# Start-up load order on the sync queue: constants, input, first adaLN blocks and NSA input projection weights

A Trainium2 kernel in raw Bass, reviewed for correctness before it was run.

## The reference

~~~python
import jax
import jax.numpy as jnp
from jax import lax
import numpy as np
D_MODEL = 1024
BATCH = 1
SEQ = 512
DEPTH = 2
N_MIXERS = 2
EPS = 1e-6
NEG = -1e30
BIG = 1e9
ROPE_THETA = 500000.0
NSA_HEADS = 16
NSA_KV_GROUPS = 2
NSA_HEADS_PER_GROUP = NSA_HEADS // NSA_KV_GROUPS
HEAD_DIM = D_MODEL // NSA_HEADS
ROT_DIM = HEAD_DIM // 4
CMP_BLOCK = 32
CMP_STRIDE = 16
CMP_HIDDEN = 256
SEL_BLOCK = 64
SEL_TOPN = 8
WINDOW = 512
NSA_Q_BLOCK = 64
NSA_BRANCHES = 3
NSA_Q_COLS = NSA_HEADS * HEAD_DIM
NSA_KV_COLS = NSA_KV_GROUPS * HEAD_DIM
NSA_GATE_COLS = NSA_BRANCHES * NSA_HEADS
NSA_IN_COLS = NSA_Q_COLS + 2 * NSA_BRANCHES * NSA_KV_COLS + NSA_GATE_COLS
MLSTM_HEADS = 4
MLSTM_V_DIM = D_MODEL // MLSTM_HEADS
MLSTM_QK_DIM = MLSTM_V_DIM // 2
MLSTM_CHUNK = 64
GATE_SOFTCAP = 15.0
MLSTM_IN_COLS = 2 * MLSTM_HEADS * MLSTM_QK_DIM + 2 * MLSTM_HEADS * MLSTM_V_DIM + 2 * MLSTM_HEADS
N_EXPERTS = 32
N_GROUPS = 4
EXPERTS_PER_GROUP = N_EXPERTS // N_GROUPS
TOP_K = 2
D_EXPERT = 512
MOE_BLOCK = 128
kernel_name = 'hybrid_nsa_mlstm_grouped_moe_adaln'
def rms_norm(x, gain):
    xf = x.astype(jnp.float32)
    y = xf * lax.rsqrt(jnp.mean(xf * xf, axis=-1, keepdims=True) + EPS)
    return (y * gain.astype(jnp.float32)).astype(x.dtype)
def softcap(a):
    return GATE_SOFTCAP * jnp.tanh(a / GATE_SOFTCAP)
def partial_rope(x, pos):
    half = ROT_DIM // 2
    inv_freq = ROPE_THETA ** (-jnp.arange(half, dtype=jnp.float32) / half)
    ang = pos.astype(jnp.float32)[:, None] * inv_freq[None, :]
    cos = jnp.cos(ang)[:, None, :]
    sin = jnp.sin(ang)[:, None, :]
    xr = x[..., :ROT_DIM].astype(jnp.float32)
    x1, x2 = xr[..., :half], xr[..., half:]
    rot = jnp.concatenate([x1 * cos - x2 * sin, x2 * cos + x1 * sin], axis=-1).astype(x.dtype)
    return jnp.concatenate([rot, x[..., ROT_DIM:]], axis=-1)
def split_cols(a, sizes):
    return jnp.split(a, np.cumsum(sizes)[:-1].tolist(), axis=-1)
def to_group_major(a):
    return jnp.transpose(a, (0, 2, 1, 3))
def nsa_compress(a, pe, w1, b1, w2, b2):
    B, S, G, dh = a.shape
    nc = (S - CMP_BLOCK) // CMP_STRIDE + 1
    idx = np.arange(nc)[:, None] * CMP_STRIDE + np.arange(CMP_BLOCK)[None, :]
    blocks = a[:, idx] + pe[None, None, :, None, :]
    blocks = blocks.transpose(0, 1, 3, 2, 4).reshape(B, nc, G, CMP_BLOCK * dh)
    return jax.nn.gelu(blocks @ w1 + b1) @ w2 + b2
def nsa_mixer(h, w_in, w_out, q_gain, k_gain, cmp_pe, cmp_w1, cmp_b1, cmp_w2, cmp_b2):
    B, S, _ = h.shape
    G, R, dh, QB = NSA_KV_GROUPS, NSA_HEADS_PER_GROUP, HEAD_DIM, NSA_Q_BLOCK
    f32 = jnp.float32
    pos = jnp.arange(S, dtype=jnp.int32)
    q, kc, vc, ks, vs, kw, vw, gates = split_cols(h @ w_in, [NSA_Q_COLS] + [NSA_KV_COLS] * 6 + [NSA_GATE_COLS])
    q = partial_rope(rms_norm(q.reshape(B, S, NSA_HEADS, dh), q_gain), pos)
    ks = partial_rope(rms_norm(ks.reshape(B, S, G, dh), k_gain[1]), pos)
    kw = partial_rope(rms_norm(kw.reshape(B, S, G, dh), k_gain[2]), pos)
    kc = nsa_compress(kc.reshape(B, S, G, dh), cmp_pe[0], cmp_w1[0], cmp_b1[0], cmp_w2[0], cmp_b2[0])
    vc = nsa_compress(vc.reshape(B, S, G, dh), cmp_pe[1], cmp_w1[1], cmp_b1[1], cmp_w2[1], cmp_b2[1])
    nc = kc.shape[1]
    cmp_pos = jnp.arange(nc, dtype=jnp.int32) * CMP_STRIDE + (CMP_BLOCK - 1)
    kc = to_group_major(partial_rope(rms_norm(kc, k_gain[0]), cmp_pos))
    vc = to_group_major(vc)
    ns = S // SEL_BLOCK
    ks_blk = to_group_major(ks).reshape(B, G, ns, SEL_BLOCK, dh)
    vs_blk = to_group_major(vs.reshape(B, S, G, dh)).reshape(B, G, ns, SEL_BLOCK, dh)
    pad = ((0, 0), (0, 0), (WINDOW, 0), (0, 0))
    kw_pad = jnp.pad(to_group_major(kw), pad)
    vw_pad = jnp.pad(to_group_major(vw.reshape(B, S, G, dh)), pad)
    r, u = SEL_BLOCK // CMP_STRIDE, CMP_BLOCK // CMP_STRIDE
    c_idx = (r * np.arange(ns)[:, None, None] + np.arange(r)[None, :, None] + np.arange(u)[None, None, :]).reshape(ns, -1)
    cmp_to_sel = jnp.asarray((c_idx[:, :, None] == np.arange(nc)[None, None, :]).sum(1).T.astype(np.float32))
    n_top = min(SEL_TOPN, ns)
    scale = HEAD_DIM ** -0.5
    blk = jnp.arange(ns, dtype=jnp.int32)
    bi = jnp.arange(B)[:, None, None, None]
    gi = jnp.arange(G)[None, :, None, None]
    def attend_block(args):
        qb, gb, s0 = args
        t = s0 + jnp.arange(QB, dtype=jnp.int32)
        sc = jnp.einsum('bgrqd,bgcd->bgrqc', qb, kc).astype(f32) * scale
        valid_c = cmp_pos[None, :] <= t[:, None]
        p_c = jnp.where(valid_c, jax.nn.softmax(jnp.where(valid_c, sc, NEG), axis=-1), 0.0)
        o_c = jnp.einsum('bgrqc,bgcd->bgrqd', p_c.astype(vc.dtype), vc)
        imp = jnp.einsum('bgrqc,cj->bgqj', p_c, cmp_to_sel)
        cur = t // SEL_BLOCK
        forced = (blk[None, :] == 0) | (blk[None, :] == cur[:, None]) | (blk[None, :] == cur[:, None] - 1)
        allowed = blk[None, :] <= cur[:, None]
        imp = jnp.where(allowed, jnp.where(forced, BIG, imp), -BIG)
        _, sel = lax.top_k(imp, n_top)
        k_g = ks_blk[bi, gi, sel].reshape(B, G, QB, n_top * SEL_BLOCK, dh)
        v_g = vs_blk[bi, gi, sel].reshape(B, G, QB, n_top * SEL_BLOCK, dh)
        kpos = (sel[..., None] * SEL_BLOCK + jnp.arange(SEL_BLOCK, dtype=jnp.int32)).reshape(B, G, QB, n_top * SEL_BLOCK)
        valid_s = kpos[:, :, None] <= t[:, None]
        ss = jnp.einsum('bgrqd,bgqkd->bgrqk', qb, k_g).astype(f32) * scale
        p_s = jax.nn.softmax(jnp.where(valid_s, ss, NEG), axis=-1)
        o_s = jnp.einsum('bgrqk,bgqkd->bgrqd', p_s.astype(v_g.dtype), v_g)
        kwb = lax.dynamic_slice_in_dim(kw_pad, s0, WINDOW + QB, axis=2)
        vwb = lax.dynamic_slice_in_dim(vw_pad, s0, WINDOW + QB, axis=2)
        wpos = s0 - WINDOW + jnp.arange(WINDOW + QB, dtype=jnp.int32)
        valid_w = (wpos[None, :] <= t[:, None]) & (wpos[None, :] > t[:, None] - WINDOW) & (wpos[None, :] >= 0)
        sw = jnp.einsum('bgrqd,bgkd->bgrqk', qb, kwb).astype(f32) * scale
        p_w = jax.nn.softmax(jnp.where(valid_w, sw, NEG), axis=-1)
        o_w = jnp.einsum('bgrqk,bgkd->bgrqd', p_w.astype(vwb.dtype), vwb)
        return gb[:, 0][..., None] * o_c + gb[:, 1][..., None] * o_s + gb[:, 2][..., None] * o_w
    nq = S // QB
    q_blocks = q.reshape(B, nq, QB, G, R, dh).transpose(1, 0, 3, 4, 2, 5)
    g_blocks = jax.nn.sigmoid(gates).reshape(B, nq, QB, NSA_BRANCHES, G, R).transpose(1, 0, 3, 4, 5, 2)
    starts = jnp.arange(nq, dtype=jnp.int32) * QB
    o = lax.map(attend_block, (q_blocks, g_blocks, starts))
    o = o.transpose(1, 0, 4, 2, 3, 5).reshape(B, S, NSA_Q_COLS)
    return o @ w_out
def mlstm_mixer(h, w_in, w_out, b_igate, b_fgate, norm_gain):
    B, S, _ = h.shape
    NH, dqk, dv, L = MLSTM_HEADS, MLSTM_QK_DIM, MLSTM_V_DIM, MLSTM_CHUNK
    f32 = jnp.float32
    q, k, v, o, ig, fg = split_cols(h @ w_in, [NH * dqk, NH * dqk, NH * dv, NH * dv, NH, NH])
    def to_heads(a, d):
        return a.reshape(B, S, NH, d).transpose(0, 2, 1, 3).astype(f32)
    q = to_heads(q, dqk)
    k = to_heads(k, dqk) * (dqk ** -0.5)
    v = to_heads(v, dv)
    li = softcap(ig.astype(f32) + b_igate.astype(f32)).transpose(0, 2, 1)
    lf = jax.nn.log_sigmoid(softcap(fg.astype(f32) + b_fgate.astype(f32))).transpose(0, 2, 1)
    nch = S // L
    def to_chunks(a):
        return jnp.moveaxis(a.reshape(B, NH, nch, L, *a.shape[3:]), 2, 0)
    causal = np.tril(np.ones((L, L), dtype=bool))
    def step(carry, xs):
        C, n, m = carry
        qc, kc, vc, lic, lfc = xs
        b = jnp.cumsum(lfc, axis=-1)
        D = jnp.where(causal, b[..., :, None] - b[..., None, :] + lic[..., None, :], NEG)
        m_inter = b + m[..., None]
        m_t = jnp.maximum(m_inter, D.max(-1))
        A = jnp.exp(D - m_t[..., None]) * jnp.einsum('bhqd,bhkd->bhqk', qc, kc)
        inter = jnp.exp(m_inter - m_t)
        num = jnp.einsum('bhqk,bhkv->bhqv', A, vc) + inter[..., None] * jnp.einsum('bhqd,bhdv->bhqv', qc, C)
        den = A.sum(-1) + inter * jnp.einsum('bhqd,bhd->bhq', qc, n)
        h_out = num / jnp.maximum(jnp.abs(den), jnp.exp(-m_t))[..., None]
        m_new = m_t[..., -1]
        w = jnp.exp(b[..., -1:] - b + lic - m_new[..., None])
        decay = jnp.exp(m_inter[..., -1] - m_new)
        C_new = decay[..., None, None] * C + jnp.einsum('bhs,bhsd,bhsv->bhdv', w, kc, vc)
        n_new = decay[..., None] * n + jnp.einsum('bhs,bhsd->bhd', w, kc)
        return (C_new, n_new, m_new), h_out
    init = (jnp.zeros((B, NH, dqk, dv), f32), jnp.zeros((B, NH, dqk), f32), jnp.zeros((B, NH), f32))
    _, hs = lax.scan(step, init, (to_chunks(q), to_chunks(k), to_chunks(v), to_chunks(li), to_chunks(lf)))
    hs = jnp.moveaxis(hs, 0, 2).reshape(B, NH, S, dv).transpose(0, 2, 1, 3)
    hs = rms_norm(hs, norm_gain).reshape(B, S, NH * dv).astype(h.dtype)
    return (jax.nn.sigmoid(o) * hs) @ w_out
def moe_ffn(h, router_w, router_b, w_gate, w_up, w_down):
    B, S, D = h.shape
    T = B * S
    f32 = jnp.float32
    xf = h.reshape(T, D)
    affinity = jax.nn.sigmoid(xf.astype(f32) @ router_w.astype(f32))
    choice = (affinity + router_b.astype(f32)).reshape(T, N_GROUPS, EXPERTS_PER_GROUP)
    group_score = lax.top_k(choice, TOP_K)[0].sum(-1)
    group = jnp.argmax(group_score, axis=-1).astype(jnp.int32)
    in_group = jnp.take_along_axis(choice, group[:, None, None], axis=1)[:, 0]
    _, local = lax.top_k(in_group, TOP_K)
    expert = group[:, None] * EXPERTS_PER_GROUP + local
    aff = jnp.take_along_axis(affinity, expert, axis=1)
    weight = (aff / aff.sum(-1, keepdims=True)).astype(h.dtype)
    A = T * TOP_K
    e_flat = expert.reshape(A)
    tok_flat = jnp.repeat(jnp.arange(T, dtype=jnp.int32), TOP_K)
    w_flat = weight.reshape(A)
    order = jnp.argsort(e_flat)
    e_s, tok_s, w_s = e_flat[order], tok_flat[order], w_flat[order]
    counts = jax.ops.segment_sum(jnp.ones((A,), jnp.int32), e_flat, num_segments=N_EXPERTS)
    starts = jnp.cumsum(counts) - counts
    padded = (counts + MOE_BLOCK - 1) // MOE_BLOCK * MOE_BLOCK
    p_ends = jnp.cumsum(padded)
    p_starts = p_ends - padded
    dest = p_starts[e_s] + (jnp.arange(A, dtype=jnp.int32) - starts[e_s])
    nb = -(-A // MOE_BLOCK) + N_EXPERTS
    P = nb * MOE_BLOCK
    buf_tok = jnp.full((P,), T, jnp.int32).at[dest].set(tok_s)
    buf_w = jnp.zeros((P,), h.dtype).at[dest].set(w_s)
    block_start = jnp.arange(nb, dtype=jnp.int32) * MOE_BLOCK
    block_expert = jnp.minimum(jnp.searchsorted(p_ends, block_start, side='right'), N_EXPERTS - 1).astype(jnp.int32)
    x_pad = jnp.concatenate([xf, jnp.zeros((1, D), h.dtype)], axis=0)
    def expert_block(args):
        e, toks, ws = args
        xb = x_pad[toks]
        hid = jax.nn.silu(xb @ w_gate[e]) * (xb @ w_up[e])
        return (hid @ w_down[e]) * ws[:, None]
    out = lax.map(expert_block, (block_expert, buf_tok.reshape(nb, MOE_BLOCK), buf_w.reshape(nb, MOE_BLOCK)))
    y = jnp.zeros((T + 1, D), h.dtype).at[buf_tok].add(out.reshape(P, D))
    return y[:T].reshape(B, S, D)
def setup_inputs(seed: int = 0) -> dict:
    key = jax.random.key(seed)
    ks = jax.random.split(key, 32)
    D = D_MODEL
    n_nsa = (DEPTH + 1) // 2
    n_ml = DEPTH // 2
    def nrm(k, shape, s):
        return jax.random.normal(k, shape, jnp.float32) * s
    return {
        'x': nrm(ks[0], (BATCH, SEQ, D), 1.0),
        'c': nrm(ks[1], (BATCH, D), 1.0),
        'ada_w': nrm(ks[2], (DEPTH, D, 6 * D), 0.5 * D ** -0.5),
        'ada_b': nrm(ks[3], (DEPTH, 6 * D), 0.02),
        'norm_mix_gain': 1.0 + nrm(ks[4], (DEPTH, D), 0.05),
        'norm_ffn_gain': 1.0 + nrm(ks[5], (DEPTH, D), 0.05),
        'nsa_w_in': nrm(ks[6], (n_nsa, D, NSA_IN_COLS), D ** -0.5),
        'nsa_w_out': nrm(ks[7], (n_nsa, NSA_Q_COLS, D), NSA_Q_COLS ** -0.5),
        'nsa_q_gain': 1.0 + nrm(ks[8], (n_nsa, HEAD_DIM), 0.05),
        'nsa_k_gain': 1.0 + nrm(ks[9], (n_nsa, NSA_BRANCHES, HEAD_DIM), 0.05),
        'nsa_cmp_pe': nrm(ks[10], (n_nsa, 2, CMP_BLOCK, HEAD_DIM), 0.1),
        'nsa_cmp_w1': nrm(ks[11], (n_nsa, 2, CMP_BLOCK * HEAD_DIM, CMP_HIDDEN), (CMP_BLOCK * HEAD_DIM) ** -0.5),
        'nsa_cmp_b1': nrm(ks[12], (n_nsa, 2, CMP_HIDDEN), 0.02),
        'nsa_cmp_w2': nrm(ks[13], (n_nsa, 2, CMP_HIDDEN, HEAD_DIM), CMP_HIDDEN ** -0.5),
        'nsa_cmp_b2': nrm(ks[14], (n_nsa, 2, HEAD_DIM), 0.02),
        'mlstm_w_in': nrm(ks[15], (n_ml, D, MLSTM_IN_COLS), D ** -0.5),
        'mlstm_b_igate': nrm(ks[16], (n_ml, MLSTM_HEADS), 0.1),
        'mlstm_b_fgate': 3.0 + nrm(ks[17], (n_ml, MLSTM_HEADS), 0.5),
        'mlstm_norm_gain': 1.0 + nrm(ks[18], (n_ml, MLSTM_HEADS, MLSTM_V_DIM), 0.05),
        'mlstm_w_out': nrm(ks[19], (n_ml, MLSTM_HEADS * MLSTM_V_DIM, D), (MLSTM_HEADS * MLSTM_V_DIM) ** -0.5),
        'router_w': nrm(ks[20], (D, N_EXPERTS), D ** -0.5),
        'router_b': nrm(ks[21], (N_EXPERTS,), 0.01),
        'moe_w_gate': nrm(ks[22], (DEPTH, N_EXPERTS, D, D_EXPERT), D ** -0.5),
        'moe_w_up': nrm(ks[23], (DEPTH, N_EXPERTS, D, D_EXPERT), D ** -0.5),
        'moe_w_down': nrm(ks[24], (DEPTH, N_EXPERTS, D_EXPERT, D), D_EXPERT ** -0.5),
    }
def reference(x, c, ada_w, ada_b, norm_mix_gain, norm_ffn_gain,
              nsa_w_in, nsa_w_out, nsa_q_gain, nsa_k_gain, nsa_cmp_pe, nsa_cmp_w1, nsa_cmp_b1, nsa_cmp_w2, nsa_cmp_b2,
              mlstm_w_in, mlstm_b_igate, mlstm_b_fgate, mlstm_norm_gain, mlstm_w_out,
              router_w, router_b, moe_w_gate, moe_w_up, moe_w_down):
    cond = jax.nn.silu(c)
    for i in range(DEPTH):
        mod = cond @ ada_w[i] + ada_b[i]
        sh_m, sc_m, g_m, sh_f, sc_f, g_f = jnp.split(mod[:, None, :], 6, axis=-1)
        hm = rms_norm(x, norm_mix_gain[i]) * (1.0 + sc_m) + sh_m
        j = i // N_MIXERS
        if i % N_MIXERS == 0:
            y = nsa_mixer(hm, nsa_w_in[j], nsa_w_out[j], nsa_q_gain[j], nsa_k_gain[j], nsa_cmp_pe[j],
                          nsa_cmp_w1[j], nsa_cmp_b1[j], nsa_cmp_w2[j], nsa_cmp_b2[j])
        else:
            y = mlstm_mixer(hm, mlstm_w_in[j], mlstm_w_out[j], mlstm_b_igate[j], mlstm_b_fgate[j], mlstm_norm_gain[j])
        x = x + g_m * y
        hf = rms_norm(x, norm_ffn_gain[i]) * (1.0 + sc_f) + sh_f
        x = x + g_f * moe_ffn(hf, router_w, router_b, moe_w_gate[i], moe_w_up[i], moe_w_down[i])
    return x
_drawn_inputs = setup_inputs
def setup_inputs(seed=0):
    import zlib
    import numpy as np
    out = dict(_drawn_inputs(seed))
    spreads = {}
    factors = {'nsa_q_gain': 3.897,
     'nsa_k_gain': 4.57,
     'nsa_cmp_b1': 8.0,
     'nsa_cmp_b2': 2.906,
     'mlstm_b_igate': 64.0,
     'mlstm_norm_gain': 2.914}
    for name, (base, spread) in spreads.items():
        noise = np.random.default_rng([zlib.crc32(name.encode()), seed]).standard_normal(out[name].shape)
        drawn = base * np.exp(spread * noise) if base else spread * noise
        out[name] = jnp.asarray(drawn.astype(out[name].dtype))
    for name, factor in factors.items():
        out[name] = (out[name] * factor).astype(out[name].dtype)
    return out
~~~

## The kernel before

This version passed the check below.

Parts that the change does not touch are left out, as marked.

~~~python
from contextlib import ExitStack
import concourse.bass as bass
from concourse import mybir
F32 = mybir.dt.float32
I32 = mybir.dt.int32
ALU = mybir.AluOpType
ACT = mybir.ActivationFunctionType
AX = mybir.AxisListType.X
P = 128
SEQ, D = 512, 1024
NT, KD = SEQ // P, D // P
LAYERS = 2
EPS = 1e-6
NEG = -1e30
HEADS, GROUPS, DH = 16, 2, 64
PAIRS = HEADS // 2
ROT = DH // 4
HALF = ROT // 2
CMP_BLOCK, CMP_STRIDE, CMP_HIDDEN = 32, 16, 256
NCMP = (SEQ - CMP_BLOCK) // CMP_STRIDE + 1
NC = 32
CMP_CHUNKS = CMP_BLOCK * DH // P
SEL_BLOCK, SEL_TOPN, WINDOW = 64, 8, 512
assert SEQ // SEL_BLOCK <= SEL_TOPN and WINDOW >= SEQ and NCMP < NC
NSA_COLS = HEADS * DH + 6 * GROUPS * DH + 3 * HEADS
SCALE = DH ** -0.5
MH, DQK, DV = 4, 128, 256
SOFTCAP = 15.0
EXPERTS, EGROUPS, EPG, DE = 32, 4, 8, 512
SLOTS = 128
OVERFLOW = 7
NB = EXPERTS + OVERFLOW + 1
NOBODY = SEQ
ADA_COLS = 6 * D
ADA_BLOCKS, ADA_W = 16, 384
ADA_FIRST = 6
assert ADA_BLOCKS * ADA_W == ADA_COLS
SH_M, SC_M, G_M, SH_F, SC_F, G_F = (D * i for i in range(6))
assert ADA_FIRST * ADA_W >= SC_M + D and ADA_FIRST % 2 == 0
GRANT = 1
TAKE_LAG = 3
C_ID, C_TRI, C_CAUSAL, C_CAUSAL_T, C_CMASK = 0, 128, 256, 384, 512
C_ROPE = 640
C_CROPE = C_ROPE + NT * ROT
C_ROWOK = C_CROPE + ROT
C_IOTA_E = C_ROWOK + NT
C_IOTA_8 = C_IOTA_E + EXPERTS
C_IOTA_4 = C_IOTA_8 + EXPERTS
C_TOKEN = C_IOTA_4 + EGROUPS
C_IOTA_OV = C_TOKEN + NT
C_ZERO = C_IOTA_OV + 8
C_COLS = C_ZERO + EXPERTS
AREA = 24576
SLOT = AREA // 2
UP, DOWN = KD * DE, 2 * KD * DE
A_PROB, A_PROBT = 8192, 8192 + 2048
A_KTZ = KD * NSA_COLS
A_KC = A_KTZ + 8 * SEQ
KC_ROW = 530
A_V = A_KC + 4 * KC_ROW
A_VCBD = A_V + NT * 2 * P
A_KCTZ = A_VCBD + 2 * 256
A_HGAIN = A_KCTZ + P
A_PE = A_HGAIN + 4 * DH
# ... lines 65 to 67 left out
A_SMALL = A_W2 + 4 * DH
A_CBLK = A_SMALL + 500
assert A_KC >= SLOT and A_CBLK <= AREA
LOGITS, RANKS, SLOTS_SUMMED = 1, 2, 3
CHOSEN, HOTS, SLOTS_PLACED, ROUTED = 1, 2, 3, 4
BIAS_ZEROED, ONES_SET, NSA_ZEROED = 1, 2, 3
HIDDEN, HIDDEN_T, CMP_OUT, KEY_T = 2, 3, 4, 5
CMP_VALUES, KEY_STD = 4, 5
KEY_VAR, KEY_ROW, KEY_COLUMNS = 3, 4, 5
M_QK, M_V, M_O = 0, 8192, 16384
VROW = DV + 1
M_VALS = 0
M_ROWS = M_V
M_GAIN = M_ROWS + 7 * SEQ
M_DIAG = M_GAIN + D
M_W = M_DIAG + SEQ
M_AT = M_W + 2 * SEQ
M_SQ = M_AT + 2 * SEQ
assert M_V <= DOWN and M_VALS + NT * MH * VROW <= M_V and M_SQ + DV <= M_O
LF, CUM_B, U_IN, U_MAX, EXP_M, ZERO = range(6)
R_W, R_B = 0, KD * EXPERTS
R_AFF, R_CH, R_EQ, R_MSK, R_E1, R_E2, R_SUM, R_BLK, R_SLOT, R_F, R_TMP = (288 + 128 * i for i in range(11))
R_S = 288 + 128 * 11
R_GATE = 2304
R_SLOTS = R_GATE + D
def build_trunk(nc, x, c, ada_w, ada_b, norm_mix_gain, norm_ffn_gain,
                nsa_w_in, nsa_w_out, nsa_q_gain, nsa_k_gain, nsa_cmp_pe, nsa_cmp_w1, nsa_cmp_b1, nsa_cmp_w2, nsa_cmp_b2,
                mlstm_w_in, mlstm_b_igate, mlstm_b_fgate, mlstm_norm_gain, mlstm_w_out,
                router_w, router_b, moe_w_gate, moe_w_up, moe_w_down, consts, slot_index, out):
    x_d = x.rearrange("b (t p) d -> p (b t) d", p=P)
    out_d = out.rearrange("b (t p) d -> p (b t) d", p=P)
# ... lines 99 to 103 left out
    with ExitStack() as ctx:
        def sb(name, shape, dt=F32):
            return ctx.enter_context(nc.sbuf_tensor(name, shape, dt))
        hf_dram = [nc.dram_tensor(f"hf_{l}", (SEQ, D), F32).ap() for l in range(LAYERS)]
        z_dram = [nc.dram_tensor(f"z_{l}", (2 * SEQ, D), F32).ap() for l in range(LAYERS)]
# ... lines 109 to 127 left out
        ps = ctx.enter_context(nc.psum_tensor("ps", [P, 8, 512], F32))
        sems = {}
        def sem(name):
            if name not in sems:
                sems[name] = ctx.enter_context(nc.semaphore(name))
# ... lines 133 to 137 left out
        ssq, rstd, eps = small[:, 0:4], small[:, 4:8], small[:, 104:105]
        w_in0 = area[:, 0:A_KTZ].rearrange("p (k n) -> p k n", k=KD)
        w1 = area[:, 0:2 * CMP_CHUNKS * CMP_HIDDEN].rearrange("p (a m n) -> p a m n", a=2, m=CMP_CHUNKS)
        w_out = [area[:, lo:lo + KD * D].rearrange("p (k n) -> p k n", k=KD) for lo in (0, M_O)]
# ... lines 142 to 180 left out
        ml_diag = area[:, M_DIAG:M_DIAG + SEQ]
        ml_sq = area[:, M_SQ:M_SQ + DV]
        ml_li = gates[:, 104:136].rearrange("p (t g) -> p t g", t=NT)
        ml_cols = gates[:, 136:168].rearrange("p (a n) -> p a n", a=2)
        ml_den, ml_scale, ml_ssq = small[:, 24:40], small[:, 44:60], small[:, 80:96]
        def ml_row(i):
            return area[:, M_ROWS + i * SEQ:M_ROWS + (i + 1) * SEQ]
        def ml_w(u):
            return area[:, M_W + u * SEQ:M_W + (u + 1) * SEQ]
        def ml_at(u):
            return area[:, M_AT + u * SEQ:M_AT + (u + 1) * SEQ]
        xb = [hn[:, D * u:D * u + D] for u in range(2)]
        zb = [hn[:, 2 * D + D * u:2 * D + D * u + D] for u in range(2)]
        z_in = [[v[:, D * (2 * u + k):D * (2 * u + k) + D] for k in range(2)] for v in (hn, area[:, DOWN:SLOT]) for u in range(2)]
        xbT = hT[:, 0:D].rearrange("p (k s) -> p k s", k=KD)
        hid, sig, hidT = hT[:, 1024:1536], hT[:, 1536:2048], hT[:, 2048:2560].rearrange("p (k s) -> p k s", k=4)
        ffn_gate = arena[:, R_GATE:R_GATE + D]
        n_hot = 2 * NT
        slot_hot, block_hot, block_val = (hT[:, n_hot * lo:n_hot * hi] for lo, hi in (
            (0, SLOTS), (SLOTS, SLOTS + NB), (SLOTS + NB, SLOTS + 3 * NB)))
        def w_gu(u, m):
            return area[:, u * SLOT + m * UP:u * SLOT + m * UP + UP].rearrange("p (k n) -> p k n", k=KD)
        def w_dn(u):
            return area[:, u * SLOT + DOWN:u * SLOT + DOWN + UP].rearrange("p (k n) -> p k n", k=DE // P)
        block = ctx.enter_context(nc.Block())
        @block.sync
        def _(sp):
            def ada_load(layer, buf, b_expr, which, used):
                cols = bass.ds(b_expr * ADA_W, ADA_W)
                sp.wait_ge(sem(f"ada_read_{which}"), used + GRANT)
                u = 1 if which == "b" else 0
                sp.dma_start(buf, ada_rows[layer, :, :, cols]).then_inc(sem(f"ada_loaded_{which}"), 16)
                sp.dma_start(ada_bias[0:1, u, :], ada_b[layer:layer + 1, cols]).then_inc(sem(f"ada_loaded_{which}"), 16)
            def ada_pairs(first, n):
                with sp.Fori(first // 2, (first + n) // 2) as i:
                    ada_load(0, ada_buf[:, :, :], i * 2, "a", i)
                    ada_load(0, arena[:, 0:KD * ADA_W].rearrange("p (k n) -> p k n", k=KD), i * 2 + 1, "b", i)
            def expert_load(l, e_expr, u, before):
                row = bass.ds(e_expr + l * EXPERTS, 1)
                parts = [area[:, u * SLOT + lo:u * SLOT + lo + UP].rearrange("p (e k n) -> p e k n", e=1, k=k)
                         for lo, k in ((0, KD), (UP, KD), (DOWN, DE // P))]
                if before is not None:
                    sp.wait_ge(sem(f"gu_{l}"), before * 2 - 1)
                sp.dma_start(parts[0], gate_rows[:, row, :, :]).then_inc(sem(f"wg_{l}_{u}"), 16)
                if before is not None:
                    sp.wait_ge(sem(f"gu_{l}"), before * 2)
                elif u == 1:
                    sp.wait_ge(sem(f"xb_{l}_1"), 16)
                sp.dma_start(parts[1], up_rows[:, row, :, :]).then_inc(sem(f"wu_{l}_{u}"), 16)
                if before is not None:
                    sp.wait_ge(sem(f"y_{l}"), before)
                sp.dma_start(parts[2], down_rows[:, row, :, :]).then_inc(sem(f"wd_{l}_{u}"), 16)
            def moe_loads(l):
                sp.wait_ge(sem("w_out_used"), NT * (l + 1))
                sp.dma_start(arena[:, R_W:R_B].rearrange("p (k e) -> p k e", k=KD),
                             router_w.rearrange("(k p) e -> p k e", p=P)).then_inc(sem("router_w"), 16)
                sp.dma_start(arena[:, R_B:R_B + EXPERTS],
                             router_b.rearrange("(o e) -> o e", o=1).to_broadcast([P, EXPERTS])).then_inc(sem("router_w"), 16)
                sp.dma_start(arena[:, R_SLOTS:R_SLOTS + SLOTS], slot_index.to_broadcast([P, SLOTS])).then_inc(sem("router_w"), 16)
                for t in range(NT):
                    sp.wait_ge(sem("hn_ready"), NT * (2 * l + 1) + t + 1)
                    sp.dma_start(hf_dram[l][t * P:(t + 1) * P, :], hnt[:, t, :]).then_inc(sem("hf_stored"), 16)
                expert_load(l, 0, 0, None)
                expert_load(l, 1, 1, None)
                if l == 0:
                    sp.wait_ge(sem("ffn_gate"), 1)
                with sp.Fori(1, EXPERTS // 2) as i:
                    if l == 0:
                        ada_load(1, ada_buf[:, :, :], i - 1, "next", i - 1)
                    for u in range(2):
                        expert_load(l, i * 2 + u, u, i * 2 + (u - 1))
                if l == 0:
                    ada_load(1, ada_buf[:, :, :], ADA_BLOCKS - 1, "next", ADA_BLOCKS - 1)
                    sp.wait_ge(sem("gu_0"), 2 * (EXPERTS - 1))
                    sp.dma_start(area[:, M_QK:M_V].rearrange("p (k n) -> p k n", k=KD), mlstm_rows[:, :, 0:qk]).then_inc(sem("w_qk"), 16)
                    sp.wait_ge(sem("ada_read_next"), ADA_BLOCKS + GRANT)
                    sp.dma_start(gain_tile[2], norm_mix_gain[1:2, :].to_broadcast([P, D])).then_inc(sem("norm_gain"), 16)
                sp.wait_ge(sem("route_dve"), 4 * l + ROUTED)
                n_ov = sp.value_load(route[0:1, 0:1], min_val=0, max_val=OVERFLOW)
                with sp.If(n_ov > 0), sp.Fori(0, n_ov) as j:
                    e = sp.value_load(route[0:1, bass.ds(j + 1, 1)], min_val=0, max_val=EXPERTS - 1)
                    expert_load(l, e, 1, j + EXPERTS)
                sp.wait_ge(sem(f"y_{l}"), n_ov + EXPERTS)
                sp.wait_ge(sem("z_whole"), l + 1)
                rows = z_dram[l].rearrange("(k t p) d -> p k t d", k=2, p=P)
                for t in range(NT):
                    for k in range(2):
                        sp.dma_start(z_in[t][k], rows[:, k, t, :]).then_inc(sem(f"z_in_{t}"), 16)
            qk, vo = 2 * MH * DQK, MH * DV
            sp.dma_start(cond[:, 0:KD], c.rearrange("b (p k) -> p (b k)", k=KD)).then_inc(sem("c_loaded"), 16)
            sp.dma_start(cs[:, :], consts).then_inc(sem("consts"), 16)
            sp.wait_ge(sem("filled"), BIAS_ZEROED)
            ada_pairs(0, ADA_FIRST)
            sp.dma_start(xs[:, :, :], x_d).then_inc(sem("x_ready_0"), 16)
            sp.dma_start(gain_tile[0], norm_mix_gain[0:1, :].to_broadcast([P, D])).then_inc(sem("norm_gain"), 16)
            w_rows = nsa_w_in[0].rearrange("(k p) n -> p k n", p=P)
            for h in range(2):
                sp.dma_start(w_in0[:, 4 * h:4 * h + 4, :], w_rows[:, 4 * h:4 * h + 4, :]).then_inc(sem("w_in_0"), 16)
            for g, src in enumerate((nsa_q_gain[0:1, :], nsa_k_gain[0, 1:2, :], nsa_k_gain[0, 2:3, :], nsa_k_gain[0, 0:1, :])):
                sp.dma_start(hgain[:, g * DH:g * DH + DH], src.to_broadcast([P, DH])).then_inc(sem("nsa_small"), 16)
            with nc.allow_non_contiguous_dma(reason="4096 position embeddings, once"):
                for a in range(2):
                    sp.dma_start(pe_t[:, a, :], nsa_cmp_pe[0, a].rearrange("(m r) d -> (r d) m", r=2))\
                      .then_inc(sem("nsa_small"), 16)
            sp.dma_start(b1_row, nsa_cmp_b1.rearrange("o a n -> o (a n)")).then_inc(sem("nsa_small"), 16)
            sp.dma_start(b2_row, nsa_cmp_b2.rearrange("o a n -> o (a n)")).then_inc(sem("nsa_small"), 16)
            for a in range(2):
                sp.dma_start(w2[:, a, :, :], nsa_cmp_w2[0, a].rearrange("(m p) n -> p m n", p=P)).then_inc(sem("nsa_small"), 16)
            ada_pairs(ADA_FIRST, ADA_BLOCKS - ADA_FIRST)
            sp.wait_ge(sem("ada_read_a"), ADA_BLOCKS // 2 + GRANT)
            sp.dma_start(gain_tile[1], norm_ffn_gain[0:1, :].to_broadcast([P, D])).then_inc(sem("norm_gain"), 16)
            sp.wait_ge(sem("proj0_ready"), 4 * NT)
            for a in range(2):
                sp.dma_start(w1[:, a, :, :], nsa_cmp_w1[0, a].rearrange("(m p) n -> p m n", p=P)).then_inc(sem("w1"), 16)
            sp.wait_ge(sem("cmp_pe"), HIDDEN)
            sp.dma_start(w_out[0], nsa_w_out[0].rearrange("(k p) n -> p k n", p=P)).then_inc(sem("w_out_loaded"), 16)
            moe_loads(0)
            sp.dma_start(gates[:, 0:64].rearrange("p (k n) -> p k n", k=KD), mlstm_rows[:, :, qk + 2 * vo:]).then_inc(sem("w_gates"), 16)
            sp.dma_start(gates[:, 96:100], mlstm_b_igate.to_broadcast([P, MH])).then_inc(sem("w_gates"), 16)
            sp.dma_start(gates[:, 100:104], mlstm_b_fgate.to_broadcast([P, MH])).then_inc(sem("w_gates"), 16)
            for t in range(NT):
                sp.wait_ge(sem(f"z_in_{t}"), 32)
            sp.dma_start(area[:, M_O:AREA].rearrange("p (k n) -> p k n", k=KD), mlstm_rows[:, :, qk + vo:qk + 2 * vo])\
              .then_inc(sem("w_o"), 16)
            sp.wait_ge(sem("x_ready_2"), NT)
            sp.dma_start(area[:, M_V:M_O].rearrange("p (k n) -> p k n", k=KD), mlstm_rows[:, :, qk:qk + vo]).then_inc(sem("w_v"), 16)
            sp.wait_ge(sem("hn_ready"), 3 * NT)
            sp.dma_start(gain_tile[3], norm_ffn_gain[1:2, :].to_broadcast([P, D])).then_inc(sem("norm_gain"), 16)
            sp.wait_ge(sem("proj1_ready"), 16)
            sp.dma_start(area[:, M_GAIN:M_GAIN + D],
                         mlstm_norm_gain.rearrange("o h d -> o (h d)").to_broadcast([P, D])).then_inc(sem("ml_gain"), 16)
            sp.wait_ge(sem("proj1_ready"), 24)
            sp.dma_start(w_out[1], mlstm_w_out[0].rearrange("(k p) n -> p k n", p=P)).then_inc(sem("w_out_loaded"), 16)
            moe_loads(1)
            for t in range(NT):
                sp.wait_ge(sem("x_ready_4"), t + 1)
                sp.dma_start(out_d[:, t, :], xs[:, t, :]).then_inc(sem("out_stored"), 16)
            sp.wait_ge(sem("out_stored"), 16 * NT)
        @block.gpsimd
        def _(pool):
            last_row = pool.to_reg(SEQ - 1)
            last_z = pool.to_reg(2 * SEQ - 1)
            pool.memset(ada_bias[:, :, :], 0.0).then_inc(sem("filled"), 1)
            pool.memset(eps, EPS)
            pool.memset(ones[:, :], 1.0).then_inc(sem("filled"), 1)
            pool.memset(area[:, A_KTZ:A_HGAIN], 0.0).then_inc(sem("filled"), 1)
            def settled():
                pool.sem_inc(sem("pool_settled"), 1)
            def norm_shift(n):
                shift = SH_F if n % 2 else SH_M
                for t in range(NT):
                    pool.wait_ge(sem("hn_scaled"), NT * n + t + 1)
                    pool.tensor_tensor(hnt[:, t, :], hnt[:, t, :], mods[:, shift:shift + D], ALU.add)\
                        .then_inc(sem("hn_ready"), 1)
            def gather(l, b_expr, u, transposed):
                src = slot_tok[:, bass.ds(b_expr, 1)]
                if transposed is not None:
                    pool.wait_ge(sem(f"xb_used_{l}"), transposed)
                pool.tensor_copy(slot_cur[:, u:u + 1], src).then_inc(sem(f"slot_cur_{l}_{u}"), 1)
            def gather_go(l, u, nth):
                pool.wait_ge(sem(f"slot_cur_{l}_{u}"), nth)
                settled()
                pool.indirect_dma_start(xb[u], None, hf_dram[l], bass.IndirectOffsetOnAxis(ap=slot_cur[:, u:u + 1], axis=0),
                                        bounds_check=last_row, oob_is_err=False).then_inc(sem(f"xb_{l}_{u}"), 16)
            def store(l, b_expr, u, stored=None):
                pool.wait_ge(sem(f"zb_{l}"), b_expr + 1 + GRANT)
                pool.tensor_copy(row_cur[:, u:u + 1], slot_row[:, bass.ds(b_expr, 1)]).then_inc(sem(f"row_cur_{l}"), 1)
                pool.wait_ge(sem(f"row_cur_{l}"), b_expr + 1)
                settled()
                pool.indirect_dma_start(z_dram[l], bass.IndirectOffsetOnAxis(ap=row_cur[:, u:u + 1], axis=0), zb[u], None,
                                        bounds_check=last_z, oob_is_err=False).then_inc(sem(stored or f"z_stored_{l}_{u}"), 16)
            def moe_pool(l):
                pool.wait_ge(sem("route_dve"), 4 * l + SLOTS_PLACED)
                pool.wait_ge(sem("hf_stored"), 16 * NT * (l + 1))
                for b in range(4):
                    gather(l, b, b % 2, b - 1 if b > 1 else None)
                    gather_go(l, b % 2, b // 2 + 1)
                with pool.Fori(2, EXPERTS // 2) as i:
                    for u in range(2):
                        gather(l, i * 2 + u, u, i * 2 + u - 1)
                        gather_go(l, u, i + 1)
                        store(l, i * 2 + u - 4, u)
                for b in range(EXPERTS - 4, EXPERTS):
                    store(l, b, b % 2)
                pool.wait_ge(sem("route_dve"), 4 * l + ROUTED)
                n_ov = pool.value_load(route[0:1, 0:1], min_val=0, max_val=OVERFLOW)
                with pool.If(n_ov > 0), pool.Fori(0, n_ov) as j:
                    gather(l, j + EXPERTS, 0, j + EXPERTS)
# ... lines 369 to 393 left out
        def _(pe):
# ... lines 395 to 425 left out
            def nsa_project(t, g):
# ... lines 427 to 429 left out
                for k in range(KD):
                    ins = pe.matmul(ps[:, g, 0:cols.stop - cols.start], hTk[:, k, t * P:(t + 1) * P], w_in0[:, k, cols],
                                    start=(k == 0), stop=(k == KD - 1))
                ins.then_inc(sem("proj0_ready"), 1)
# ... lines 434 to 616 left out
                    if job >= 4:
                        pe.wait_ge(sem("proj1_taken"), job - 3)
                    return ps[:, job % 4, :]
                pe.wait_ge(sem("w_qk"), 16)
                w = area[:, M_QK:M_V].rearrange("p (k n) -> p k n", k=KD)
                for r in range(2 * MH):
                    o = begin(r)
                    for k in range(KD):
                        ins = pe.matmul(o, w[:, k, r * P:(r + 1) * P], hTk[:, k, :], start=(k == 0), stop=(k == KD - 1))
                    ins.then_inc(sem("proj1_ready"), 1)
                pe.wait_ge(sem("w_gates"), 48)
                wg = gates[:, 0:64].rearrange("p (k n) -> p k n", k=KD)
                for t in range(NT):
                    for k in range(KD):
                        ins = pe.matmul(ps[:, 4, t * 8:(t + 1) * 8], hTk[:, k, t * P:(t + 1) * P], wg[:, k, :],
                                        start=(k == 0), stop=(k == KD - 1))
                ins.then_inc(sem("ml_gate_pe"), 1)
                for part, (name, lo) in enumerate((("w_v", M_V), ("w_o", M_O))):
                    pe.wait_ge(sem(name), 16)
                    w = area[:, lo:lo + KD * D].rearrange("p (k n) -> p k n", k=KD)
                    for t in range(NT):
                        for half in range(2):
                            o = begin(8 + 8 * part + 2 * t + half)
                            for k in range(KD):
                                ins = pe.matmul(o, hTk[:, k, t * P:(t + 1) * P], w[:, k, half * 512:(half + 1) * 512],
                                                start=(k == 0), stop=(k == KD - 1))
                            ins.then_inc(sem("proj1_ready"), 1)
                    if part == 0:
                        pe.wait_ge(sem("ml_gate_dve"), 2)
                        for t in range(NT):
                            pe.transpose(ps[0:MH, 5, t * P:(t + 1) * P], ml_li[:, t, MH:2 * MH], ident)
                            ins = pe.transpose(ps[0:MH, 6, t * P:(t + 1) * P], ml_li[:, t, 0:MH], ident)
                        ins.then_inc(sem("ml_gate_pe"), 1)
            def mlstm():
                pe.wait_ge(sem("ml_gate_act"), 2)
                for t in range(NT):
                    pe.transpose(ps[:, 7, t * MH:(t + 1) * MH], ml_row(U_IN)[0:MH, t * P:(t + 1) * P], ident[0:MH, 0:MH])
                    ins = pe.transpose(ps[:, 7, 64 + t * MH:64 + (t + 1) * MH], ml_row(EXP_M)[0:MH, t * P:(t + 1) * P],
                                       ident[0:MH, 0:MH])
                ins.then_inc(sem("ml_gate_pe"), 1)
                pe.wait_ge(sem("ml_ones"), 1)
                def ml_u(h):
                    if h < 2:
                        pe.wait_ge(sem("ml_gate_act"), 3)
                    else:
                        pe.wait_ge(sem("ml_w"), NT * (h - 1))
                        pe.wait_ge(sem("ml_diag"), h - 1)
                    pe.matmul(ps[:, 6 + h % 2, :], ml_sel[:, h, :], ml_row(U_MAX)[0:MH, :], start=True, stop=True)\
                      .then_inc(sem("ml_u"), 1)
                ml_u(0)
                pe.wait_ge(sem("proj1_taken"), 24)
                for h in range(MH):
                    def ml_scores(j):
                        n = NT * h + j
                        if n >= 2:
                            pe.wait_ge(sem("ml_at"), n - 1)
                        pe.matmul(ps[:, 4 + n % 2, 0:(NT - j) * P], qT[:, MH + h, j * P:(j + 1) * P], qT[:, h, j * P:SEQ],
                                  start=True, stop=True).then_inc(sem("ml_s"), 1)
                    def ml_values(j):
                        n = NT * h + j
                        pe.wait_ge(sem("ml_at"), n + 1)
                        for t in reversed(range(j, NT)):
                            if j == 0 and h:
                                pe.wait_ge(sem("ml_out"), NT * (h - 1) + t + 1)
                            ins = pe.matmul(ps[:, t, 0:VROW], ml_at(n % 2)[:, (t - j) * P:(t - j + 1) * P], ml_vals[:, j, h, :],
                                            start=(j == 0), stop=(j == t))
                        ins.then_inc(sem("ml_num"), 1)
                    ml_scores(0)
                    for j in range(NT):
                        if j + 1 < NT:
                            ml_scores(j + 1)
                        ml_values(j)
                        if j == 1 and h + 1 < MH:
                            ml_u(h + 1)
                for t in range(NT):
                    pe.wait_ge(sem("ml_tile"), t + 1)
                    if t == 0:
                        pe.wait_ge(sem("ml_at"), NT * MH)
                        pe.wait_ge(sem("ml_diag"), MH)
                    for half in range(2):
                        if t >= 2:
                            pe.wait_ge(sem(f"mo_{'ad'[half]}"), t - 1)
                        for k in range(4):
                            ins = pe.transpose(ps[:, 4 + 2 * (t % 2) + half, k * P:(k + 1) * P],
                                               hnt[:, t, (4 * half + k) * P:(4 * half + k + 1) * P], ident)
                        ins.then_inc(sem("mo_tr"), 1)
                pe.wait_ge(sem("mo_a"), NT)
                pe.wait_ge(sem("mo_d"), NT)
            pe.sem_inc(sem("ada_summed"), GRANT)
            pe.wait_ge(sem("filled"), ONES_SET)
            pe.wait_ge(sem("consts"), 16)
            with pe.Fori(0, ADA_FIRST // 2) as i:
                for u in range(2):
                    ada_sum(u, i * 2 + u)
            norm_transposes(0)
            pe.wait_ge(sem("w_in_0"), 32)
            for i in range(8):
                nsa_project(i // 4, i % 4)
                ada_sum(i % 2, ADA_FIRST + i)
            for g in range(4):
                nsa_project(2, g)
                if ADA_FIRST + 8 + g < ADA_BLOCKS:
                    ada_sum(g % 2, ADA_FIRST + 8 + g)
            kcv_transposes(0)
            nsa_transposes(0)
            for g in range(4):
                nsa_project(3, g)
            kcv_transposes(1)
            nsa_transposes(1)
            kcv_transposes(2)
            nsa_transposes(2)
            kcv_transposes(3)
            compress()
            pe.wait_ge(sem("qT_a"), NT)
            pe.wait_ge(sem("qT_d"), NT)
            for t in range(NT + 2):
                if t < NT:
                    cmp_scores(t)
                if t >= 2:
                    cmp_transposes(t - 2)
            pe.wait_ge(sem("pcT_ready"), NT)
            pe.wait_ge(sem("cmp_act"), CMP_VALUES)
            pe.wait_ge(sem("ada_mods"), ADA_BLOCKS + GRANT)
            for n in range(len(units) + 4):
                if n < len(units):
                    scores(n)
                if 3 <= n < len(units) + 3:
                    prob_transposes(n - 3)
                if n >= 4:
                    weighted_values(n - 4)
            pe.wait_ge(sem("oT_ready"), NT * PAIRS)
            out_project(0)
            norm_transposes(1)
            moe(0)
            norm_transposes(2)
            mlstm_project()
            mlstm()
            out_project(1)
            norm_transposes(3)
            moe(1)
        @block.scalar
        def _(act):
            count = [0]
            def link(ins):
                count[0] += 1
                ins.then_inc(sem("act_chain"), 1)
                act.wait_ge(sem("act_chain"), count[0])
            def ada_take(b):
                act.wait_ge(sem("ada_summed"), b + 1 + GRANT)
                act.activation(mods[:, bass.ds(b * ADA_W, ADA_W)], ps[:, 7, 0:ADA_W], ACT.Copy).then_inc(sem("ada_mods"), 1)
            def norm(n):
                act.wait_ge(sem("filled"), ONES_SET)
                for t in range(NT + TAKE_LAG):
                    if t < NT:
                        act.wait_ge(sem(f"x_ready_{n}"), 16 if n == 0 else t + 1)
                        link(act.activation(ps[:, 4:6, :], xs[:, t, :].rearrange("p (a n) -> p a n", a=2), ACT.Square,
                                            accum_out=ssq[:, t:t + 1]))
                        act.activation(rstd[:, t:t + 1], ssq[:, t:t + 1], ACT.Sqrt, bias=eps, scale=1.0 / D)\
                           .then_inc(sem("norm_std"), 1)
                    if t >= TAKE_LAG:
                        norm_take(n, t - TAKE_LAG)
            def norm_take(n, t):
                act.wait_ge(sem("hT_tr"), 2 * (NT * n + t) + 1)
                act.activation(hTk[:, 0:4, t * P:(t + 1) * P], ps[:, (t % 2) * 2, :].rearrange("p (k s) -> p k s", k=4),
                               ACT.Copy).then_inc(sem("hT_a"), 1)
            def nsa_take(t, g):
                u = t % 2
                if t >= 2:
                    act.wait_ge(sem("nsa_tr"), t - 1)
                    act.wait_ge(sem("kcv_tr"), t - 1)
                act.wait_ge(sem("filled"), NSA_ZEROED)
                act.wait_ge(sem("proj0_ready"), 4 * t + g + 1)
                if g < 2:
                    ins = act.activation(nrm[u][:, 512 * g:512 * g + 512], ps[:, g, :], ACT.Copy)
                elif g == 2:
                    act.activation(kcv[u], ps[:, 2, 0:256], ACT.Copy)
                    act.activation(nrm[u][:, 1024:1152], ps[:, 2, 256:384], ACT.Copy)
                    ins = act.activation(vals[:, t, 0, :], ps[:, 2, 384:512], ACT.Copy)
                else:
                    act.activation(nrm[u][:, 1152:1280], ps[:, 3, 0:128], ACT.Copy)
                    act.activation(vals[:, t, 1, :], ps[:, 3, 128:256], ACT.Copy)
                    ins = act.activation(gates[:, t * 48:(t + 1) * 48], ps[:, 3, 256:304], ACT.Sigmoid)
                ins.then_inc(sem("proj0_taken"), 1)
            def nsa_std(t):
                act.wait_ge(sem("head_var"), t + 1)
                act.activation(head_rstd(t % 2), head_rstd(t % 2), ACT.Sqrt).then_inc(sem("head_std"), 1)
# ... lines 803 to 956 left out
            act.activation(cond[:, KD:2 * KD], cond[:, 0:KD], ACT.Sigmoid).then_inc(sem("cond_sig"), 1)
            with act.Fori(0, ADA_FIRST) as b:
                ada_take(b)
            norm(0)
            for i in range(8):
                nsa_take(i // 4, i % 4)
                ada_take(ADA_FIRST + i)
            for b in range(ADA_FIRST + 8, ADA_BLOCKS):
                ada_take(b)
            nsa_std(0)
# ... lines 967 to 997 left out
        def _(dve):
# ... lines 999 to 1019 left out
            def norm(n, produce=None):
                scale = SC_F if n % 2 else SC_M
                dve.wait_ge(sem("norm_gain"), 16 * (n + 1))
                if n != 3:
                    dve.wait_ge(sem("ada_mods"), (ADA_FIRST, ADA_BLOCKS, 2 * ADA_BLOCKS)[n] + GRANT)
                link(dve.scalar_tensor_tensor(out=mods[:, scale:scale + D], in0=mods[:, scale:scale + D], scalar=1.0,
                                              in1=gain_tile[n], op0=ALU.add, op1=ALU.mult))
# ... lines 1027 to 1176 left out
            def routing(l):
# ... lines 1178 to 1186 left out
                OV, CUM, EXC = (a(R_S + 96 + 32 * i, 32) for i in range(3))
                QUAD = [a(R_S + 192 + 4 * i, 4) for i in range(4)]
                AT_BLOCK, AT_SLOT = (a(R_S + 208 + 8 * i, 8) for i in range(2))
                OVX = a(R_S + 256, 8)
                CNT = a(R_S + 264, 32)
                OVC = a(R_S + 296, 8 * EXPERTS)
# ... lines 1193 to 1254 left out
                token = bc(cs[:, C_TOKEN:C_TOKEN + NT], [P, NT, NB])
                first, second = slice(0, NT), slice(NT, 2 * NT)
                dve.tensor_tensor(vals2[:, second, 0:NB], at_block[:, second, :], token, ALU.mult)
                dve.tensor_tensor(vals2[:, second, NB:2 * NB], at_block[:, second, :], token, ALU.mult)
                link(dve.tensor_tensor(vals2[:, first, 0:NB], at_block[:, first, :], token, ALU.mult))
                dve.scalar_tensor_tensor(out=vals2[:, first, NB:2 * NB], in0=at_block[:, first, :], scalar=-float(SEQ),
                                         in1=vals2[:, first, 0:NB], op0=ALU.mult, op1=ALU.add).then_inc(sem("route_dve"), 1)
                dve.wait_ge(sem("route_pe"), 3 * l + SLOTS_SUMMED)
                dve.tensor_scalar(EQ[:, 0:NB], ps[:, 6, 384:384 + NB], float(NOBODY), None, ALU.add)
# ... lines 1264 to 1389 left out
            arena_buf = arena[:, 0:KD * ADA_W].rearrange("p (k n) -> p k n", k=KD)
            def ada_pairs(first, n):
                with dve.Fori(first // 2, (first + n) // 2) as i:
                    ada_block("a", ada_buf, 0, i, i * 2, i * 2)
                    ada_block("b", arena_buf, 1, i, i * 2 + 1, i * 2)
# ... lines 1395 to 1397 left out
            link(dve.tensor_tensor(cond[:, KD:2 * KD], cond[:, KD:2 * KD], cond[:, 0:KD], ALU.mult))
            dve.wait_ge(sem("filled"), BIAS_ZEROED)
            ada_pairs(0, ADA_FIRST)
            dve.wait_ge(sem("consts"), 16)
            norm(0)
            ada_pairs(ADA_FIRST, ADA_BLOCKS - ADA_FIRST)
            dve.wait_ge(sem("nsa_small"), 16 * 10)
            dve.wait_ge(sem("filled"), NSA_ZEROED)
            nsa_norm(0)
            nsa_norm(1)
# ... lines 1408 to 1433 left out
def constants():
# ... lines 1435 to 1453 left out
    cs[0:2 * NC, C_CROPE:C_CROPE + ROT] = angles(np.tile(slot_end, 2))
# ... lines 1455 to 1459 left out
_INS = ["x", "c", "ada_w", "ada_b", "norm_mix_gain", "norm_ffn_gain",
        "nsa_w_in", "nsa_w_out", "nsa_q_gain", "nsa_k_gain", "nsa_cmp_pe", "nsa_cmp_w1", "nsa_cmp_b1", "nsa_cmp_w2",
        "nsa_cmp_b2", "mlstm_w_in", "mlstm_b_igate", "mlstm_b_fgate", "mlstm_norm_gain", "mlstm_w_out",
        "router_w", "router_b", "moe_w_gate", "moe_w_up", "moe_w_down"]
def kernel(**inputs):
# ... lines 1465 to 1470 left out
    args = [nc.dram_tensor(name, a.shape, mybir.dt.from_np(a.dtype), kind="ExternalInput").ap() for name, a in host.items()]
    result = nc.dram_tensor("out_0", (1, SEQ, D), F32, kind="ExternalOutput").ap()
# ... lines 1473 to 1476 left out
~~~

## The change

The start-up loads are rearranged so that the first adaLN weight blocks reach the chip as early as possible. The constants, the input `xs` and a first slice of the NSA input weights are fitted between pairs of blocks, filling the queue while SP waits for a buffer to be read. `nsa_w_in` is now loaded in eight slices, one per contraction tile, instead of two halves. PE waits for the constants only after the first six adaLN sums, just before the transposes that use the identity, and its wait on the weights counts eight loads.

~~~diff
--- before.py
+++ after.py
@@ -267,16 +267,21 @@
                     for k in range(2):
                         sp.dma_start(z_in[t][k], rows[:, k, t, :]).then_inc(sem(f"z_in_{t}"), 16)
             qk, vo = 2 * MH * DQK, MH * DV
             sp.dma_start(cond[:, 0:KD], c.rearrange("b (p k) -> p (b k)", k=KD)).then_inc(sem("c_loaded"), 16)
+            w_rows = nsa_w_in[0].rearrange("(k p) n -> p k n", p=P)
+            def w_in_load(first, n):
+                for k in range(first, first + n):
+                    sp.dma_start(w_in0[:, k, :], w_rows[:, k, :]).then_inc(sem("w_in_0"), 16)
+            sp.wait_ge(sem("filled"), BIAS_ZEROED)
+            ada_pairs(0, 2)
             sp.dma_start(cs[:, :], consts).then_inc(sem("consts"), 16)
-            sp.wait_ge(sem("filled"), BIAS_ZEROED)
-            ada_pairs(0, ADA_FIRST)
+            w_in_load(0, 1)
+            ada_pairs(2, 2)
             sp.dma_start(xs[:, :, :], x_d).then_inc(sem("x_ready_0"), 16)
+            ada_pairs(4, ADA_FIRST - 4)
             sp.dma_start(gain_tile[0], norm_mix_gain[0:1, :].to_broadcast([P, D])).then_inc(sem("norm_gain"), 16)
-            w_rows = nsa_w_in[0].rearrange("(k p) n -> p k n", p=P)
-            for h in range(2):
-                sp.dma_start(w_in0[:, 4 * h:4 * h + 4, :], w_rows[:, 4 * h:4 * h + 4, :]).then_inc(sem("w_in_0"), 16)
+            w_in_load(1, KD - 1)
             for g, src in enumerate((nsa_q_gain[0:1, :], nsa_k_gain[0, 1:2, :], nsa_k_gain[0, 2:3, :], nsa_k_gain[0, 0:1, :])):
                 sp.dma_start(hgain[:, g * DH:g * DH + DH], src.to_broadcast([P, DH])).then_inc(sem("nsa_small"), 16)
             with nc.allow_non_contiguous_dma(reason="4096 position embeddings, once"):
                 for a in range(2):
@@ -703,14 +708,14 @@
                 pe.wait_ge(sem("mo_a"), NT)
                 pe.wait_ge(sem("mo_d"), NT)
             pe.sem_inc(sem("ada_summed"), GRANT)
             pe.wait_ge(sem("filled"), ONES_SET)
-            pe.wait_ge(sem("consts"), 16)
             with pe.Fori(0, ADA_FIRST // 2) as i:
                 for u in range(2):
                     ada_sum(u, i * 2 + u)
+            pe.wait_ge(sem("consts"), 16)
             norm_transposes(0)
-            pe.wait_ge(sem("w_in_0"), 32)
+            pe.wait_ge(sem("w_in_0"), 16 * KD)
             for i in range(8):
                 nsa_project(i // 4, i % 4)
                 ada_sum(i % 2, ADA_FIRST + i)
             for g in range(4):
~~~

## The check

The check is the build for the chip, then a run in the instruction-level simulator with its race detector on. The run must end, and the outputs must be finite and agree with the reference within bounds. The ways it can end:

A. it passes
B. a data race: two accesses to the same memory (SBUF, PSUM or DRAM) that nothing orders, a PSUM bank conflict among them
C. a semaphore race: a wait that different increments can meet, or an increment or clear that is not ordered with a wait and can change what the wait sees
D. deadlock or hang: instructions wait on each other for ever, whether the build finds the cycle, the simulator stops, or the run times out
E. NaN or inf turns up in an output or on the way
F. wrong values: finite, but they differ from the reference by more than the check allows
G. a read of memory that was never written or still holds another tile's data, or an access out of bounds
H. the build refuses the kernel: no space, an operand or instruction that the hardware rules do not allow, or a check of the builder such as low-precision accumulation
I. the chip stops the program with an error

## The review, before the run

**The moved `consts` wait on PE (highest risk).** The six `ada_sum` calls now run with `cs` possibly unwritten, so they must not read it. The body of `ada_sum` is not shown.
- Its result lands in `mods[:, ...]` on all partitions through `ps[:, 7, 0:ADA_W]`, so it needs an all-ones stationary operand.
- The listed constant fields offer identity, triangle, masks, rope, iotas, tokens and zeros, but no ones block. `ones` comes from `pool.memset(ones[:, :], 1.0)`, and `pe.wait_ge(sem("filled"), ONES_SET)` still precedes the loop.
- `norm_transposes(0)`, which is expected to use `ident`, follows `pe.wait_ge(sem("consts"), 16)`.

**Other readers of `cs`.** DVE keeps its own `dve.wait_ge(sem("consts"), 16)` after `ada_pairs(0, ADA_FIRST)`, so its first six blocks already stood ahead of that wait. ACT's early work is the sigmoid of `cond`, `ada_take` copies, and `Square` and `Sqrt` with `eps`. Its first wait on a transpose, `hT_tr`, comes from PE after the moved wait. Any later ACT use of `cs` is therefore still ordered.

**`w_in_0` counts.** `w_in_load(0, 1)` issues one DMA and `w_in_load(1, KD - 1)` issues seven. That is 8 × 16 = 128, and PE waits for `16 * KD` = 128. Only the full total is awaited, so completion order among the eight does not matter. No other wait on this name is visible.

**`w_in0` memory.** Slice k covers `area[:, 1840k : 1840(k+1)]`, and the eight slices end at `A_KTZ` = 14720. The Pool memset covers `A_KTZ:A_HGAIN`, so it is disjoint.
- Slice 0 is issued earlier than before, when SP has seen only the grants on `ada_read_a` and `ada_read_b`.
- If adaLN scratch lay in this range, blocks 6 to 15 would already have collided with the weights in the earlier version. The `arena` buffer is a separate name.
- Both sides of each DMA are [128, 1840] with a contiguous last dimension.

**adaLN buffer handshake.** `ada_pairs(0, 2)`, `(2, 2)` and `(4, 2)` give loops over i = 0, 1 and 2. The waits are 1, 2 and 3 on each `ada_read_*` semaphore and the blocks are 0 to 5, exactly the sequence of the former single loop. The consumer loops still run three trips, with the same totals of `ada_loaded_a` and `ada_loaded_b`. `BIAS_ZEROED` is still awaited before the first bias row is written.

**Deadlock.** `cond` is loaded first and needs nothing else. SP's wait at i = 1 needs DVE to have read pair 0. The wait at i = 2 needs pair 1, and possibly PE sums and ACT takes. None of these now waits for `consts`, `xs` or the weights. Those three loads block no earlier link in the chain. `xs` is first needed in ACT's `norm(0)`, after all six takes.

**`xs` and `gain_tile[0]`.** `xs` moves ahead of pair 2 only. It already stayed live during blocks 6 to 15, so it shares no adaLN storage. `gain_tile[0]` is still issued after all six blocks and is still the first `norm_gain` increment.

**PSUM.** Bank 7 for the sums, banks 4 and 5 for `Square`, and the transpose banks keep their semaphores. Only timing moves.

**Build.** The three loops have a single trip, a form not used with static bounds before. Two consecutive `ada_pairs` loops on SP already built. `w_rows` is defined before `w_in_load` is called.

**Numerics.** The same bytes go to the same places, and the matmul order is unchanged.

Least trust: the moved `consts` wait, because `ada_sum` is hidden.

A 93%, B 2%, C 1%, D 1%, E 0.5%, F 0.5%, G 1%, H 1%, I 0%.

Forecast: A.

## The result

The version passed the check.

## Which parts matter

Each of these was run through the same check:

- the change without its part at lines 271 to 278 (from `sp.dma_start(cs[:, :], consts).then_inc(sem("consts"), 16)`) of the kernel before: deadlocked ("DeadlockException: Deadlock detected! / simulate(): machine quiescent with 48 timeline(s) still parked — deadlock: /   core 0 I-3764: parked on SemWait { wait: SyncWait { sync_type: semaphore, id: 111, ant_name: Some("proj0_ready"), wait_mode: sem_ge_imm, wait_value: Some(1), wait_reg: None }, receive_overhead_ns: 8 }")
- the change without its part at lines 707 to 707 (from `pe.wait_ge(sem("consts"), 16)`) of the kernel before: passed the check
- the change without its part at lines 711 to 712 (from `norm_transposes(0)`) of the kernel before: failed with a semaphore race ("SemaphoreRace: PE (I-883) waits for semaphore $107 w_in_0 >= 32, which can be met by SP (I-97) (incremented it to 32) and also by SP (I-103) (incremented it to 128): on hardware the wait may pass after either.")

## Why

**Weight loads against PE's wait.** This is the coupling the runs show to be essential. SP issues `w_in_load(0, 1)` and `w_in_load(1, KD - 1)`. That is 1 + 7 = 8 DMAs of 16 each, so `w_in_0` ends at 128. PE waits with `pe.wait_ge(sem("w_in_0"), 16 * KD)`, also 128. The wait asks for the full total, so it passes only when every slice has landed, in whatever order they finish.

Two runs with a part left out break the two sides separately.

- **New wait, old loads.** SP issues two DMAs, so the semaphore stops at 32. In PE's code the wait for 128 stands after `norm_transposes(0)` and before the first `nsa_project`, which makes the first increment of `proj0_ready`. In ACT's code `nsa_take(0, 0)` comes after `norm(0)` and waits for `4 * t + g + 1` = 1. ACT therefore waits for PE, and PE waits for 96 counts that SP never issues. The tool reported a park on `proj0_ready` at 1, one of 48 parked timelines. It does not name the engine, but the value fits ACT's wait.
- **New loads, old wait.** PE waits for 32 while eight loads count up to 128. The tool says the wait "can be met by SP (I-97) (incremented it to 32) and also by SP (I-103) (incremented it to 128)". Counted out, I-97 to I-103 are seven instructions with totals 32, 48, …, 128, which fits the second to the eighth load. PE could have begun `nsa_project` with most slices still in flight.

**The `consts` wait on PE.** In the passing version `pe.wait_ge(sem("consts"), 16)` stands directly before `norm_transposes(0)`. With the early wait also kept at its old place, the check still passed, so its removal is a matter of timing. That the passing version runs six `ada_sum` calls with no `consts` wait, without a reported race, supports the view that they do not read `cs`.

Whether the later wait is needed is not settled. The run without lines 711 to 712 also lacked it, but stopped on the `w_in_0` race. DVE waits for `consts` before `norm(0)`, and Pool's `hn_ready` follows `hn_scaled`, which is expected to come from DVE's norm. PE may already be ordered through that chain, but the increment of `hn_scaled` and the start of `norm_transposes` are among the lines left out. The version with only this wait missing was not run.

**The adaLN handshake.** `ada_pairs(0, 2)`, `ada_pairs(2, 2)` and `ada_pairs(4, ADA_FIRST - 4)` run i = 0, 1 and 2. They wait for `used + GRANT` = 1, 2 and 3 and load blocks 0 to 5, as the single loop did. A split that restarted i at 0 would have reloaded early blocks and waited for grants already given (not run).

**Memory reached earlier.** Slice 0 of `w_in0` now lands between adaLN pairs. It lies in `area[:, 0:1840]`. Pool clears `area[:, A_KTZ:A_HGAIN]`, which starts at 14720, and the second adaLN buffer is in `arena`. `xs` was already live during blocks 6 to 15 in the version before.

The evidence does not settle whether the new order is faster.

## On a chip

The pass gives no time on a chip, so whether the reordering helps is open: the Trainium skill's "DMA: Bandwidth & Descriptors" says all DMAs share the same 16 engines and interleave. The same page says that with several DMAs in flight on one semaphore a partial count can be met before an earlier one has landed. The code waits for the full 128, so that hazard is closed for these eight loads.

## The review in hindsight

The forecast was right. The step that decided it was the `w_in_0` count: "That is 8 × 16 = 128, and PE waits for `16 * KD` = 128", with the remark that only the full total is awaited. Both failing runs break exactly that equality, once as a deadlock and once as a semaphore race. The trip-by-trip count of the three `ada_pairs` calls closed another risk.

The ranking of risks followed what was hidden. The moved `consts` wait was put first and named as the place of least trust, which was fair with `ada_sum` left out; the pass shows that its early position was not needed. Its later copy was not shown to be needed either. The review traced ACT through `hT_tr` and noted DVE's own `consts` wait, but did not follow DVE's `norm(0)` and Pool's `hn_ready` towards PE. That chain, part of which is left out, might have shown the new wait to be a second safeguard. The coupled edit on SP and PE is the one where neither half works alone, but its count could be checked in full from the printed code.

## What to carry to other kernels

When a load is cut into more DMAs on one semaphore, recount the increments and recheck every wait on it in the same edit: a wait above the total hangs, and a wait below it, with nothing holding back the later loads, is a semaphore race. Wait for the full total when several DMAs are in flight on one semaphore, because the DMA skill page says a partial count does not tell which bytes have landed. When a loop is split around other loads, check that the index, the wait values and the block numbers continue the old sequence.
